# A change to a kernel

A Trainium2 kernel in Tile. Each change is traced through the code before it is run; then its result is given, and at the end why.

## The inputs

From the reference program:

~~~python
D_MODEL = 2048
BATCH = 1
SEQ = 256
DEPTH = 2
MIX_WIDTH = D_MODEL
ATTN_WIDTH = MIX_WIDTH // 2
RWKV_WIDTH = MIX_WIDTH - ATTN_WIDTH
HEAD_DIM = 64
ATTN_HEADS = ATTN_WIDTH // HEAD_DIM
ATTN_KV_HEADS = 4
ATTN_GROUP = ATTN_HEADS // ATTN_KV_HEADS
KV_WIDTH = ATTN_KV_HEADS * HEAD_DIM
WINDOW = 128
ATTN_BLOCK = WINDOW
ROPE_THETA = 10000.0
RWKV_HEAD = 64
RWKV_HEADS = RWKV_WIDTH // RWKV_HEAD
DECAY_LORA = max(32, int(round(1.8 * RWKV_WIDTH ** 0.5 / 32)) * 32)
AAA_LORA = max(32, int(round(1.8 * RWKV_WIDTH ** 0.5 / 32)) * 32)
MV_LORA = max(32, int(round(1.3 * RWKV_WIDTH ** 0.5 / 32)) * 32)
GATE_LORA = max(32, int(round(0.6 * RWKV_WIDTH ** 0.8 / 32)) * 32)
RWKV_GN_EPS = 64e-5
FFN_HIDDEN = -(-8 * D_MODEL // (3 * 256)) * 256
LN_EPS = 1e-5
N_MOD = 6
DEEPNORM_ALPHA = (2.0 * DEPTH) ** 0.25
DEEPNORM_BETA = (8.0 * DEPTH) ** -0.25
ATTN_COLS = ATTN_WIDTH + 2 * KV_WIDTH
RWKV_COLS = 3 * RWKV_WIDTH + DECAY_LORA + AAA_LORA + GATE_LORA
~~~

The reference program's inputs, by name, type and shape:

~~~text
x: float32 [1, 256, 2048]
c: float32 [1, 2048]
positions: int32 [1, 256]
w_ada: float32 [2, 2048, 12288]
b_ada: float32 [2, 12288]
w_in: float32 [2, 2048, 4896]
attn_sinks: float32 [2, 16]
rwkv_mu: float32 [2, 3360]
rwkv_w0: float32 [2, 1024]
rwkv_w2: float32 [2, 64, 1024]
rwkv_a0: float32 [2, 1024]
rwkv_a2: float32 [2, 64, 1024]
rwkv_g2: float32 [2, 160, 1024]
rwkv_k_k: float32 [2, 1024]
rwkv_k_a: float32 [2, 1024]
rwkv_r_k: float32 [2, 16, 64]
rwkv_gn_w: float32 [2, 1024]
rwkv_gn_b: float32 [2, 1024]
rwkv_v0: float32 [1, 1024]
rwkv_v1: float32 [1, 1024, 32]
rwkv_v2: float32 [1, 32, 1024]
w_out: float32 [2, 2048, 2048]
ln1_w: float32 [2, 2048]
ln1_b: float32 [2, 2048]
w_gate_up: float32 [2, 2048, 11264]
w_down: float32 [2, 5632, 2048]
ln2_w: float32 [2, 2048]
ln2_b: float32 [2, 2048]
~~~

## The kernel

This version passes the check below. Parts that the changes do not touch are left out, as marked.

~~~python
import math
from contextlib import ExitStack
import concourse.bass as bass
import concourse.tile as tile
from concourse import mybir
from concourse.masks import make_identity
from concourse._compat import with_exitstack
F32 = mybir.dt.float32
F32R = mybir.dt.float32r
I32 = mybir.dt.int32
AF = mybir.ActivationFunctionType
ALU = mybir.AluOpType
AX = mybir.AxisListType
PSUM = bass.MemoryType.PSUM
DRAM = bass.MemoryType.DRAM
P = 128
D = 2048
T = 256
L = 2
KT = D // P
F = 5632
N_IN = 4896
AW = 1024
KVW = 256
RW = 1024
NPAIR = 8
CH = 64
NCH = T // CH
R0 = AW + 2 * KVW
LORA0 = R0 + 3 * RW
THETA = 10000.0
GN_EPS = 64e-5
LN_EPS = 1e-5
ALPHA = (2.0 * L) ** 0.25
DECAY = math.exp(-0.5)
NEG = -3.0e38
TWO_PI = 2.0 * math.pi
@with_exitstack
def hybrid_trunk_kernel(
    ctx: ExitStack,
    tc: tile.TileContext,
# ... lines 42 to 45 left out
):
    nc = tc.nc
    V, S, G, PE = nc.vector, nc.scalar, nc.gpsimd, nc.tensor
    dma = nc.sync.dma_start
    const = ctx.enter_context(tc.tile_pool(name="const", bufs=1))
    lhsp = ctx.enter_context(tc.tile_pool(name="lhsp", bufs=17))
    wp = ctx.enter_context(tc.tile_pool(name="wp", bufs=2))
    adap = ctx.enter_context(tc.tile_pool(name="adap", bufs=1))
    acc_ps = ctx.enter_context(tc.tile_pool(name="acc_ps", bufs=4, space=PSUM))
    ps = ctx.enter_context(tc.tile_pool(name="ps", bufs=4, space=PSUM))
    dram = ctx.enter_context(tc.tile_pool(name="dram", bufs=1, space=DRAM))
    def bank(name="mb"):
        return ps.tile([P, 512], F32, tag="mb", name=name)
    ident = const.tile([P, P], F32, name="ident")
    make_identity(nc, ident)
    bones = const.tile([P, P], F32, name="bones")
# ... lines 62 to 64 left out
    cent = const.tile([P, P], F32, name="cent")
    V.scalar_tensor_tensor(cent, bones, -1.0 / 64, ident, ALU.mult, ALU.add)
    rmask = const.tile([P, T], F32, name="rmask")
    V.memset(rmask, 1.0)
    V.memset(rmask.rearrange("p (c s) -> p c s", s=CH)[:, :, 0:1], 0.0)
    amask = const.tile([P, P], F32, name="amask")
    G.memset(amask, 1.0)
    for r0, c0, cmp in ((64, 0, ALU.is_gt), (0, 64, ALU.is_ge), (64, 64, ALU.is_ge)):
        blk = amask[r0:r0 + 64, c0:c0 + 64]
        G.affine_select(out=blk, in_=blk, pattern=[[1, 64]], compare_op=cmp, fill=0.0,
                        base=0, channel_multiplier=-1)
    G.memset(amask[0:64, 0:64], 0.0)
    wmask = const.tile([P, 2, P], F32, name="wmask")
    G.memset(wmask, 0.0)
    G.affine_select(out=wmask[:, 0, :], in_=wmask[:, 0, :], pattern=[[1, P]],
                    compare_op=ALU.is_gt, fill=NEG, base=0, channel_multiplier=-1)
    G.affine_select(out=wmask[:, 1, :], in_=wmask[:, 1, :], pattern=[[-1, P]],
                    compare_op=ALU.is_ge, fill=NEG, base=0, channel_multiplier=1)
    tinit = const.tile([P, 8, 32], F32, name="tinit")
# ... lines 84 to 86 left out
        G.affine_select(out=blk, in_=blk, pattern=[[-4, 8], [1, 32]], compare_op=ALU.is_equal,
                        fill=0.0, base=-q, channel_multiplier=0)
    mhalf = const.tile([P, 8], F32, name="mhalf")
    G.memset(mhalf, -0.5)
    PC = {}
    par = [const.tile([P, 2, P], F32, name=f"par{l}") for l in range(L)]
    DN = 27 + 8 * 6
    der = [const.tile([P, DN], F32, name=f"der{l}") for l in range(L)]
    mods = [const.tile([P, 6 * KT], F32, name=f"mods{l}") for l in range(L)]
    nsink = [const.tile([P, 16], F32, name=f"nsink{l}") for l in range(L)]
    with tc.tile_pool(name="setup", bufs=1) as sp:
        for l in range(L):
            prow = sp.tile([P, 2, P], F32, tag="prow", name=f"prow{l}")
# ... lines 100 to 122 left out
            V.tensor_copy(par[l].rearrange("p a b -> p (a b)"), pt[:, 0:2 * P])
    def prm(l, nm, i, n=1):
        o = PC[nm] + i
        return par[l][:, o // P, o % P:o % P + n]
    DO = {"omu": 0, "w0h": 27, "a0h": 35, "kah": 43, "okah": 51, "v0h": 59, "kkh": 67}
    def drv(l, nm, i, n=1):
        return der[l][:, DO[nm] + i:DO[nm] + i + n]
    for l in range(L):
# ... lines 131 to 139 left out
    cond = const.tile([P, KT], F32, name="cond")
    dma(cond, c.rearrange("b (p j) -> (b p) j", j=KT))
    S.activation(cond, cond, AF.Silu)
    cosk = const.tile([P, 2, 32], F32, name="cosk")
    sink_ = const.tile([P, 2, 32], F32, name="sink_")
    cosq = const.tile([P, 2, 32], F32, name="cosq")
    sinq = const.tile([P, 2, 32], F32, name="sinq")
    with tc.tile_pool(name="rope", bufs=1) as rp:
        import numpy as np
        inv = (np.float32(THETA) ** (-np.arange(0, 64, 2, dtype=np.float32) / np.float32(64))).astype(np.float32)
        invt = rp.tile([P, 32], F32, name="invt")
        for i in range(32):
            G.memset(invt[:, i:i + 1], float(inv[i]))
        posi = rp.tile([P, 2], I32, name="posi")
        dma(posi, positions.rearrange("b (t p) -> p (b t)", p=P), allow_slow_non_contiguous=True)
        posf = rp.tile([P, 2], F32, name="posf")
        V.tensor_copy(posf, posi)
        ang = rp.tile([P, 2, 32], F32, name="ang")
        for t in range(2):
            V.tensor_scalar_mul(ang[:, t, :], invt, posf[:, t:t + 1])
        kf = rp.tile([P, 2, 32], F32, name="kf")
# ... lines 161 to 166 left out
        for cc in (c1, c2, c3):
            V.scalar_tensor_tensor(ang, kf, -cc, ang, ALU.mult, ALU.add)
        lim = 3.1415925
        rc = rp.tile([P, 2, 32], F32, name="rc")
        V.tensor_scalar_add(rc, ang, math.pi / 2)
        wrap = rp.tile([P, 2, 32], F32, name="wrap")
# ... lines 173 to 180 left out
    def ada_steps(l, mod, half):
        src = w_ada[l].rearrange("(p j) n -> p j n", j=KT)
        n0 = mod * D + half * 1024
        acc = adap.tile([P, 1024], F32, tag="aacc", name="aacc")
        for j in range(KT):
            t = adap.tile([P, 1024], F32, tag="ast", name="ast", bufs=3)
            dma(t, src[:, j, n0:n0 + 1024])
            if j == 0:
                V.tensor_scalar_mul(acc, t, cond[:, 0:1])
            else:
                V.scalar_tensor_tensor(acc, t, cond[:, j:j + 1], acc, ALU.mult, ALU.add)
            yield
        col = mod * KT + half * 8
        for q in range(2):
            b = bank()
            for i in range(4):
                PE.transpose(b[:, i * P:(i + 1) * P], acc[:, (4 * q + i) * P:(4 * q + i + 1) * P], ident)
            V.reduce_sum(mods[l][:, col + 4 * q:col + 4 * q + 4], b.rearrange("p (i k) -> p i k", k=P), axis=AX.X)
        m = mods[l][:, col:col + 8]
        V.scalar_tensor_tensor(m, m, 1.0 if mod in (1, 4) else 0.0, prm(l, "b_ada", col, 8), ALU.add, ALU.add)
        yield
    def ada_all(units):
        for u in units:
            yield from ada_steps(*u)
    def halves(l, *ms):
        return [(l, m, h) for m in ms for h in (0, 1)]
    for _ in ada_all([(0, 1, 0), (0, 0, 0), (0, 1, 1), (0, 0, 1)]):
        pass
    ada_rest = ada_all(halves(0, 2, 4, 3, 5) + halves(1, 1, 0, 2, 4, 3, 5))
    def pump(n=1):
        for _ in range(n):
            next(ada_rest, None)
    def md(l, mod, kt, n=1):
        return mods[l][:, mod * KT + kt:mod * KT + kt + n]
    def split_lhs(name="lh"):
        return lhsp.tile([P, 2, T], F32R, tag="lhs", name=name)
    def make_u(pool, xt, scale, bias):
        us = []
        for k2 in range(KT // 2):
            b = bank().rearrange("p (k t) -> p k t", k=2)
            for i in range(2):
                for t in range(2):
                    PE.transpose(b[:, i, t * P:(t + 1) * P], xt[t][:, (2 * k2 + i) * P:(2 * k2 + i + 1) * P], ident)
            for i in range(2):
                kt = 2 * k2 + i
                uf = pool.tile([P, T], F32, tag="uf", name="uf", bufs=2)
                S.activation(uf, b[:, i, :], AF.Identity, bias=bias(kt), scale=scale(kt))
                u = split_lhs("u")
                V.tensor_copy(u[:, 0, :], uf)
                V.tensor_tensor(u[:, 1, :], uf, u[:, 0, :].bitcast(F32), ALU.subtract)
                us.append(u)
        return us
    def stream(srcs, W, kts, lhs, pieces, banks, first=True, last=True, pump_every=1):
        nk = max(1, 2048 // W)
        nk = 1 << (nk.bit_length() - 1)
        no = max(1, 1024 // W)
        n = len(kts)
        for i0 in range(0, n, nk):
            m = min(nk, n - i0)
            raw = wp.tile([P, 2048], F32, tag="raw", name="raw", bufs=3)
            rv = raw[:, 0:m * W].rearrange("p (k w) -> p k w", w=W)
            for dst, src in srcs(rv, kts[i0], m):
                dma(dst, src)
            for o0 in range(0, m, no):
                mo = min(no, m - o0)
                hi = wp.tile([P, 1024], F32R, tag="hi", name="hi", bufs=3)
                lo = wp.tile([P, 1024], F32R, tag="lo", name="lo", bufs=2)
                fl = raw[:, o0 * W:(o0 + mo) * W]
                S.copy(hi[:, 0:mo * W], fl)
                V.tensor_tensor(lo[:, 0:mo * W], fl, hi[:, 0:mo * W].bitcast(F32), ALU.subtract)
                for o in range(mo):
                    i = i0 + o0 + o
                    lt = lhs[i]
                    st, sp_ = first and i == 0, last and i == n - 1
                    for t in range(2):
                        xh, xl = lt[:, 0, t * P:(t + 1) * P], lt[:, 1, t * P:(t + 1) * P]
                        for q, (c0, w) in enumerate(pieces):
                            bt = banks[t][q][:, 0:w]
                            PE.matmul(bt, lhsT=xh, rhs=hi[:, o * W + c0:o * W + c0 + w], start=st, stop=False)
                            PE.matmul(bt, lhsT=xh, rhs=lo[:, o * W + c0:o * W + c0 + w], start=False, stop=False)
                        for q, (c0, w) in enumerate(pieces):
                            bt = banks[t][q][:, 0:w]
                            PE.matmul(bt, lhsT=xl, rhs=hi[:, o * W + c0:o * W + c0 + w], start=False, stop=sp_)
                pump(pump_every)
    def acc_banks(n):
        return [[acc_ps.tile([P, 512], F32, tag="acc", name="acc") for _ in range(n)] for _ in range(2)]
    def cols(w, c0, width):
        wv = w.rearrange("(k p) n -> p k n", p=P)
        def f(rv, k0, m):
            return [(rv, wv[:, k0:k0 + m, c0:c0 + width])]
        return f
    yd = dram.tile([L, NPAIR, P, T], F32, name="yd")
    vfirst = dram.tile([NPAIR, P, T], F32, name="vfirst")
    x1d = dram.tile([2, P, D], F32, name="x1d")
    def shift_mix(l, xs, src, ci, rows=P):
        S.activation(xs, src, AF.Copy, scale=drv(l, "omu", ci)[0:rows])
        V.scalar_tensor_tensor(xs[:, 1:T], src[:, 0:T - 1], prm(l, "mu", ci)[0:rows], xs[:, 1:T], ALU.mult, ALU.add)
    def split_y(y):
        yl = split_lhs("yl")
        S.copy(yl[:, 0, :], y)
        V.tensor_tensor(yl[:, 1, :], y, yl[:, 0, :].bitcast(F32), ALU.subtract)
        return yl
    def mixer(l, us, mixp, env):
        ys = [None] * KT
        pb = mixp
        pa_cm = tc.tile_pool(name=f"pre{l}", bufs=1, reuse_waits="tile")
        pa = pa_cm.__enter__()
        bk = acc_banks(1)
        stream(cols(w_in[l], LORA0, 288), 288, list(range(KT)), us, [(0, 288)], bk)
        stl = [pa.tile([P, 512], F32, tag="stg", name="stg", bufs=2) for _ in range(2)]
        for t in range(2):
            S.copy(stl[t][:, 0:288], bk[t][0][:, 0:288])
        xwa = pa.tile([P, T], F32, name="xwa")
        gda = pb.tile([P, T], F32, name="gda")
        gdb = pb.tile([32, T], F32, name="gdb")
        twd = pa.tile([P, T], F32, name="twd")
# ... lines 297 to 308 left out
        vx = pa.tile([P, NPAIR, CH + T], F32, name="vx")
# ... lines 310 to 312 left out
        for q in range(2):
            stv = [pa.tile([P, 512], F32, tag="stg", name="stg", bufs=2) for _ in range(2)]
# ... lines 315 to 327 left out
        if l > 0:
            v1t = pa.tile([P, NPAIR, 32], F32, name="v1t")
            dma(v1t, rwkv_v1[l - 1].rearrange("(q p) n -> p q n", p=P))
            hv = twd[64:96, :]
            b = bank()
            for p in range(NPAIR):
                PE.matmul(b[64:96, 0:T], lhsT=v1t[:, p, :], rhs=vx[:, p, CH:], start=(p == 0), stop=(p == NPAIR - 1))
            S.copy(hv, b[64:96, 0:T])
            for p2 in range(4):
                b = bank()
                v2t = pa.tile([P, T], F32, tag="w2a2", name="v2t", bufs=2)
                dma(v2t[64:96, :], rwkv_v2[l - 1, :, p2 * T:(p2 + 1) * T])
                for i in range(2):
                    p = 2 * p2 + i
                    PE.matmul(b[:, i * T:(i + 1) * T], lhsT=v2t[64:96, i * P:(i + 1) * P], rhs=hv, start=True, stop=True)
                for i in range(2):
                    p = 2 * p2 + i
                    gt = pa.tile([P, T], F32, tag="t_tha", name="gt", bufs=2)
                    S.activation(gt, b[:, i * T:(i + 1) * T], AF.Tanh, scale=0.5, bias=drv(l, "v0h", p))
                    vf = pa.tile([P, T], F32, tag="t_e2", name="vf", bufs=2)
                    dma(vf, vfirst[p])
                    V.tensor_sub(vf, vf, vx[:, p, CH:])
                    V.scalar_tensor_tensor(vf, gt, 1.0, vf, ALU.add, ALU.mult)
                    V.scalar_tensor_tensor(vx[:, p, CH:], vf, 0.5, vx[:, p, CH:], ALU.mult, ALU.add)
        wrk = w_in[l][:, R0:R0 + 2 * RW].rearrange("(k p) (s n) -> p k s n", p=P, s=2)
        deferred = []
        for g in range(4):
            gsl = slice(g * T, (g + 1) * T)
            w2a2 = pa.tile([P, T], F32, tag="w2a2", name="w2a2", bufs=2)
            dma(w2a2[0:64, :], rwkv_w2[l, :, gsl])
            dma(w2a2[64:128, :], rwkv_a2[l, :, gsl])
            g2a = pb.tile([P, T], F32, tag="g2a", name="g2a", bufs=2)
            dma(g2a, rwkv_g2[l, 0:P, gsl])
            g2b = pb.tile([32, T], F32, tag="g2b", name="g2b", bufs=1)
            dma(g2b, rwkv_g2[l, P:P + 32, gsl])
            bk = acc_banks(1)
            def rk_cols(rv, k0, m, g=g):
                return [(rv[:, :, s * 256:(s + 1) * 256], wrk[:, k0:k0 + m, s, g * 256:(g + 1) * 256]) for s in range(2)]
            stream(rk_cols, 512, list(range(KT)), us, [(0, 512)], bk)
            stg = [pa.tile([P, 512], F32, tag="stg", name="stg", bufs=2) for _ in range(2)]
            for t in range(2):
                S.copy(stg[t][:, 0:512], bk[t][0])
            zb, ab, ssb, bnb = bank("zb"), bank("ab"), None, None
            for i in range(2):
                p = 2 * g + i
                PE.matmul(zb[:, i * T:(i + 1) * T], lhsT=w2a2[0:64, i * P:(i + 1) * P], rhs=twd[0:64, :], start=True, stop=True)
            for i in range(2):
                p = 2 * g + i
                PE.matmul(ab[:, i * T:(i + 1) * T], lhsT=w2a2[64:128, i * P:(i + 1) * P], rhs=xwa[64:128, :],
                          start=True, stop=True)
            st = {}
            nscr = dram.tile([2, 2, NCH, 2, 32, 32], F32, tag="nscr", name="nscr", bufs=2)
            tscr = dram.tile([2, 2, NCH, 2, 32, 32], F32, tag="tscr", name="tscr", bufs=2)
            for i in range(2):
# ... lines 382 to 387 left out
                xr = pa.tile([P, T], F32, tag="t_xr", name="xr", bufs=2)
                xk = pa.tile([P, T], F32, tag="t_xk", name="xk", bufs=2)
                shift_mix(l, xk, tb[:, T:2 * T], 8 + p)
                shift_mix(l, xr, tb[:, 0:T], p)
                lw = pa.tile([P, T], F32, tag="t_s", name="lw", bufs=3)
                S.activation(lw, zb[:, i * T:(i + 1) * T], AF.Tanh, scale=0.5, bias=drv(l, "w0h", p))
                tha = pa.tile([P, T], F32, tag="t_tha", name="tha", bufs=2)
                S.activation(tha, ab[:, i * T:(i + 1) * T], AF.Tanh, scale=0.5, bias=drv(l, "a0h", p))
                V.tensor_scalar(lw, lw, -0.5 * DECAY, -0.5 * DECAY, ALU.mult, ALU.add)
                V.tensor_tensor_scan(lw, rmask, lw, 0.0, ALU.mult, ALU.add)
                lwv = lw.rearrange("p (c s) -> p c s", s=CH)
                e1 = pb.tile([P, NCH, CH + 1], F32, tag="e1", name="e1", bufs=3)
                V.memset(e1[:, :, 0:1], 1.0)
                S.activation(e1[:, :, 1:CH + 1], lwv, AF.Exp)
                e2 = pa.tile([P, T], F32, tag="t_e2", name="e2", bufs=2)
                S.activation(e2, lw, AF.Exp, scale=-1.0)
                e2v = e2.rearrange("p (c s) -> p c s", s=CH)
                kkn = pa.tile([P, T], F32, tag="t_kkn", name="kkn", bufs=2)
# ... lines 406 to 410 left out
                rs = pb.tile([64, NCH, 2], F32, tag="rs", name="rs", bufs=4)
                rsf = rs.rearrange("p c h -> p (c h)")
                V.tensor_scalar_max(rsf, ssb[0:64, 0:2 * NCH], 1e-24)
                V.reciprocal(rsf, rsf)
                xkv = xk.rearrange("p (c s) -> p c s", s=CH)
                ar = pb.tile([P, NCH, 2 * CH], F32, tag="ar", name="ar", bufs=3)
                bkc = pa.tile([P, NCH, 2 * CH], F32, tag="bkc", name="bkc", bufs=2)
                V.scalar_tensor_tensor(ar[:, :, 0:CH], xkv, drv(l, "kkh", p), e1[:, :, 0:CH], ALU.mult, ALU.mult)
                kb2 = pa.tile([P, T], F32, tag="t_kkn", name="kb2", bufs=2)
                V.tensor_scalar(kb2, tha, prm(l, "k_k", p), prm(l, "k_k", p), ALU.mult, ALU.add)
                V.tensor_mul(kb2, kb2, xk)
                V.tensor_mul(bkc[:, :, 0:CH], kb2.rearrange("p (c s) -> p c s", s=CH), e2v)
                kp = pa.tile([P, T], F32, tag="t_s", name="kp", bufs=3)
                V.tensor_scalar(kp, tha, drv(l, "kah", p), drv(l, "okah", p), ALU.mult, ALU.add)
                V.tensor_mul(kp, kp, xk)
                V.tensor_mul(bkc[:, :, CH:], kp.rearrange("p (c s) -> p c s", s=CH), e2v)
                V.tensor_mul(ar[:, :, CH:], xr.rearrange("p (c s) -> p c s", s=CH), e1[:, :, 1:CH + 1])
                am, nn = [], []
                for h in range(2):
                    hs = slice(64 * h, 64 * h + 64)
                    aa = bank("aa")
                    for cc in range(NCH):
                        PE.matmul(aa[:, cc * P:(cc + 1) * P], lhsT=bkc[hs, cc, :], rhs=ar[hs, cc, :], start=True, stop=True)
                    aav = aa.rearrange("p (c s) -> p c s", s=P)
                    n_ = pb.tile([64, NCH, CH], F32, tag="nn", name="nn", bufs=4)
                    V.tensor_mul(n_, aav[0:64, :, 0:CH], rs[:, :, h:h + 1].to_broadcast([64, NCH, CH]))
                    a_ = pb.tile([P, NCH, P], F32, tag=f"am{h}", name="am", bufs=3)
                    V.tensor_mul(a_, aav, amask.unsqueeze(1).to_broadcast([P, NCH, P]))
                    for b_ in range(2):
                        dma(nscr[i, h, :, b_].rearrange("c s t -> s c t"),
                            n_[32 * b_:32 * b_ + 32, :, 32 * b_:32 * b_ + 32])
                    am.append(a_)
                    nn.append(n_)
                V.scalar_tensor_tensor(xr, xr, prm(l, "r_k", p), kp, ALU.mult, ALU.mult)
                bnb = bank("bnb")
                PE.matmul(bnb[:, 0:T], lhsT=bones, rhs=xr, start=True, stop=True)
                bv = pb.tile([P, T], F32, tag="bv", name="bv", bufs=3)
                V.tensor_mul(bv, bnb[:, 0:T], vx[:, p, CH:])
                V.tensor_mul(bkc, bkc, e1[:, :, CH:CH + 1].to_broadcast([P, NCH, P]))
                kb = bank("kb")
                for cc in range(NCH):
                    PE.transpose(kb[:, cc * P:(cc + 1) * P], bkc[:, cc, :], ident)
                bkt = pb.tile([P, NCH, P], F32, tag="bkt", name="bkt", bufs=3)
                S.copy(bkt.rearrange("p c s -> p (c s)"), kb)
                vb = bank("vb")
                for cc in range(NCH):
                    PE.matmul(vb[:, cc * P:(cc + 1) * P], lhsT=vx[:, p, cc * CH:cc * CH + P], rhs=cent,
                              start=True, stop=True)
                uv = pb.tile([P, NCH, P], F32, tag="uv", name="uv", bufs=3)
                S.copy(uv.rearrange("p c s -> p (c s)"), vb)
                st[i] = dict(ar=ar, e1=e1, am=am, nn=nn, bv=bv, bkt=bkt, uv=uv, rs=rs, p=p)
            if g == 3:
                pa_cm.__exit__(None, None, None)
            nb = pb.tile([P, 32, 32], F32, tag="nb", name="nb", bufs=1)
            ns = nscr.rearrange("a h c b s t -> (a h c b) (s t)")
            for q in range(4):
                dma(nb[32 * q:32 * q + 32].rearrange("p s t -> p (s t)"), ns)
            tt = pb.tile([P, 8, 32], F32, tag="ttl", name="ttl", bufs=1)
            G.tensor_copy(tt, tinit)
            for s in range(31):
                cm, w = s // 4 + 1, 31 - s
                tmp = pb.tile([P, 8, 31], F32, tag="tmp", name="tmp", bufs=1)
                V.tensor_tensor(tmp[:, 0:cm, 0:w], nb[:, s:s + 1, s + 1:].to_broadcast([P, cm, w]),
                                tt[:, 0:cm, s:s + 1].to_broadcast([P, cm, w]), ALU.mult)
                V.tensor_add(tt[:, 0:cm, s + 1:], tt[:, 0:cm, s + 1:], tmp[:, 0:cm, 0:w])
            tv = tscr.rearrange("a h c b (k q) t -> q (a h c b) k t", q=4)
            for q in range(4):
                dma(tv[q], tt[32 * q:32 * q + 32])
            for i in range(2):
                tm = pb.tile([64, 2 * NCH, CH], F32, tag="tm", name="tm", bufs=2)
                G.memset(tm[32:64, :, 0:32], 0.0)
                for b_ in range(2):
                    dma(tm[32 * b_:32 * b_ + 32, :, 32 * b_:32 * b_ + 32],
                        tscr[i, :, :, b_].rearrange("h c s t -> s (h c) t"))
                t1 = pb.tile([32, 2 * NCH, 32], F32, tag="t1", name="t1", bufs=1)
                V.transpose(t1, tm[0:32, :, 0:32])
                m1 = bank("m1")
                for h in range(2):
                    for cc in range(NCH):
                        e = h * NCH + cc
                        PE.matmul(m1[32:64, e * 32:(e + 1) * 32], lhsT=st[i]["nn"][h][0:32, cc, 32:64], rhs=t1[:, e, :],
                                  start=True, stop=True)
                m1s = pb.tile([64, 2 * NCH, 32], F32, tag="m1s", name="m1s", bufs=1)
                V.tensor_copy(m1s[32:64].rearrange("p e s -> p (e s)"), m1[32:64, 0:T])
                m2 = bank("m2")
                for e in range(2 * NCH):
                    PE.matmul(m2[0:32, e * 32:(e + 1) * 32], lhsT=m1s[32:64, e, :], rhs=tm[32:64, e, 32:64],
                              start=True, stop=True)
                V.tensor_copy(tm[0:32, :, 32:64], m2[0:32, 0:T].rearrange("p (e s) -> p e s", s=32))
                st[i]["tm"] = tm
            os_ = pb.tile([P, 2, 2 * P], F32, tag="os", name="os_", bufs=1)
            sb = [None, None]
            for cc in range(NCH):
                xb = bank("xb")
# ... lines 505 to 513 left out
                xs = pb.tile([64, 2 * P], F32, tag="xs", name="xs", bufs=2)
# ... lines 515 to 522 left out
                    V.tensor_mul(st[i]["uv"][0:64, cc, :].rearrange("p (h s) -> p h s", s=CH),
                                 ub[0:64, i * P:(i + 1) * P].rearrange("p (h s) -> p h s", s=CH),
                                 st[i]["rs"][:, cc, :].unsqueeze(2).to_broadcast([64, 2, CH]))
# ... lines 526 to 545 left out
                if cc < NCH - 1:
                    for i in range(2):
                        s_ = st[i]
                        el = s_["e1"][:, cc, CH:CH + 1]
                        sn = pb.tile([P, P], F32, tag=f"st{i}", name="sn", bufs=2)
                        if cc > 0:
                            se = pb.tile([P, P], F32, tag=f"se{i}", name="se", bufs=1)
# ... lines 553 to 561 left out
            gb = bank("gb")
            for i in range(2):
                p = 2 * g + i
                PE.matmul(gb[:, i * T:(i + 1) * T], lhsT=g2a[:, i * P:(i + 1) * P], rhs=gda, start=True, stop=False)
                PE.matmul(gb[:, i * T:(i + 1) * T], lhsT=g2b[:, i * P:(i + 1) * P], rhs=gdb, start=False, stop=True)
            osf = os_.rearrange("p c n -> p (c n)")
            sq = pb.tile([P, 4 * P], F32, tag="sq", name="sq", bufs=1)
            S.activation(sq, osf, AF.Square)
            vr = pb.tile([P, 8], F32, tag="vr", name="vr", bufs=1)
# ... lines 571 to 580 left out
            for i in range(2):
                p = 2 * g + i
                yt = pb.tile([P, T], F32, tag="yt", name="yt", bufs=2)
                y = yt
                S.activation(y, oc[:, i * T:(i + 1) * T], AF.Identity, scale=prm(l, "gn_w", p), bias=prm(l, "gn_b", p))
                V.tensor_add(y, y, st[i]["bv"])
                V.tensor_mul(y, y, gb[:, i * T:(i + 1) * T])
                if g < 3:
# ... lines 589 to 591 left out
        with tc.tile_pool(name=f"att{l}", bufs=1, reuse_waits="tile") as pt:
            qT = pt.tile([P, NPAIR, T], F32, name="qT")
            kT = pt.tile([P, 4, T], F32, name="kT")
            vt = pt.tile([P, 2, KVW], F32, name="vt")
            wa = w_in[l].rearrange("(k p) n -> p k n", p=P)
            def a_cols(rv, k0, m):
                return [(rv[:, :, 0:512], wa[:, k0:k0 + m, AW:AW + 512]), (rv[:, :, 512:1024], wa[:, k0:k0 + m, 0:512])]
            def rope(src, dst, nh, cs, sn, t, dup):
                n = nh * 64
                a = pt.tile([P, 512], F32, tag="ra", name="ra", bufs=1)
                b = pt.tile([P, 512], F32, tag="rb", name="rb", bufs=1)
# ... lines 603 to 612 left out
            def do_q(banks_q, q0):
                qr = [pt.tile([P, 512], F32, tag="qr", name="qr", bufs=2) for _ in range(2)]
                for t in range(2):
                    rope(banks_q[t], qr[t].rearrange("p (h u d) -> p h u d", u=1, d=64), 8, cosq, sinq, t, 1)
                for i2 in range(2):
                    b = bank()
                    for i in range(2):
                        for t in range(2):
                            PE.transpose(b[:, i * T + t * P:i * T + (t + 1) * P],
                                         qr[t][:, (2 * i2 + i) * P:(2 * i2 + i + 1) * P], ident)
                    S.copy(qT[:, q0 + 2 * i2:q0 + 2 * i2 + 2, :].rearrange("p a t -> p (a t)"), b)
            bk = acc_banks(2)
            stream(a_cols, 1024, list(range(KT)), us, [(0, 512), (512, 512)], bk)
            kr = [pt.tile([P, 512], F32, tag="qr", name="kr", bufs=2) for _ in range(2)]
# ... lines 627 to 640 left out
            for kv in range(4):
                mx = pt.tile([P, 8], F32, tag="mx", name="mx", bufs=2)
                pp = {}
                sb_ = {}
                for par_ in range(2):
# ... lines 646 to 654 left out
                    for n in (1, 0):
                        w = P * (n + 1)
                        for j in range(2):
                            pr = pt.tile([P, w], F32, tag=f"pr{n}", name="pr", bufs=5)
# ... lines 659 to 663 left out
                nm = pt.tile([P, 8], F32, tag="nm", name="nm", bufs=2)
                es = pt.tile([P, 8], F32, tag="es", name="es", bufs=2)
                den = pt.tile([P, 8], F32, tag="den", name="den", bufs=2)
# ... lines 667 to 682 left out
                for h in range(4):
# ... lines 684 to 687 left out
                    pts[h] = pt.tile([P, 3 * P], F32, tag="pts", name="pts", bufs=3)
# ... lines 689 to 702 left out
            for p in range(6):
                yf = pt.tile([P, T], F32, tag="yf", name="yf", bufs=1)
                dma(yf, yd[l, p])
                ys[8 + p] = split_y(yf)
        return ys
    def bcast_row(dst, l, mod):
        for q in range(4):
            b = bank()
            for i in range(4):
                PE.matmul(b[:, i * P:(i + 1) * P], lhsT=md(l, mod, 4 * q + i).to_broadcast([P, P]), rhs=ident,
                          start=True, stop=True)
            S.copy(dst[:, q * 512:(q + 1) * 512], b)
    def norm_stats(fp, z, t):
        stt = fp.tile([P, 4, 6], F32, tag="bst", name="bst", bufs=2)
        for q in range(4):
            V.bn_stats(stt[:, q, :], z[:, t, q * 512:(q + 1) * 512])
        mv = fp.tile([P, 2], F32, tag="bmv", name="bmv", bufs=2)
        V.bn_aggr(mv, stt.rearrange("p a b -> p (a b)"))
        rs = fp.tile([P, 2], F32, tag="brs", name="brs", bufs=2)
# ... lines 722 to 727 left out
    def ab_cols(fp, l, wn, bn_, l2, scm, shm):
        a = fp.tile([P, KT], F32, tag="aco", name="aco", bufs=1)
        b = fp.tile([P, KT], F32, tag="bco", name="bco", bufs=1)
        V.tensor_mul(a, prm(l, wn, 0, KT), md(l2, scm, 0, KT))
        V.tensor_mul(b, prm(l, bn_, 0, KT), md(l2, scm, 0, KT))
        V.tensor_add(b, b, md(l2, shm, 0, KT))
        return a, b
    def channel(l, ys, fp):
        z = fp.tile([P, 2, D], F32, name="z")
        gtb = fp.tile([P, D], F32, tag="gt", name="gtb")
        bcast_row(gtb, l, 2)
        for n in range(2):
            bk = acc_banks(2)
            stream(cols(w_out[l], n * 1024, 1024), 1024, list(range(KT)), ys, [(0, 512), (512, 512)], bk)
            for t in range(2):
                for q in range(2):
                    o = n * 1024 + q * 512
                    xt = fp.tile([P, 512], F32, tag="xres", name="xres", bufs=2)
# ... lines 746 to 756 left out
        lw = fp.tile([P, D], F32, tag="lnw", name="lnw", bufs=2)
        dma(lw, ln1_w[l:l + 1, :].to_broadcast([P, D]))
        lb = fp.tile([P, D], F32, tag="lnw", name="lnb", bufs=2)
# ... lines 760 to 766 left out
        gtf = fp.tile([P, D], F32, tag="gt", name="gtf")
        wg = w_gate_up[l].rearrange("(k p) (s n) -> p k s n", p=P, s=2)
        first = True
        for lo_g, hi_g in ((0, 6), (6, 11)):
            hts = []
            for f in range(lo_g, hi_g):
                def gu(rv, k0, m, f=f):
                    return [(rv[:, :, s * 512:(s + 1) * 512], wg[:, k0:k0 + m, s, f * 512:(f + 1) * 512]) for s in range(2)]
                bk = acc_banks(2)
                stream(gu, 1024, list(range(KT)), us, [(0, 512), (512, 512)], bk)
                hh = []
                for t in range(2):
                    sg = fp.tile([P, 512], F32, tag="sg", name="sg", bufs=2)
# ... lines 780 to 782 left out
                for k2 in range(2):
# ... lines 784 to 788 left out
                    ht = fp.tile([P, 2, 2 * T], F32R, tag="ht", name="ht", bufs=12)
# ... lines 790 to 795 left out
            for n in range(2):
# ... lines 797 to 799 left out
                for t in range(2):
                    for q in range(2):
                        o = n * 1024 + q * 512
                        zq = z[:, t, o:o + 512]
                        tp = fp.tile([P, 512], F32, tag="xres", name="tp", bufs=2)
# ... lines 805 to 809 left out
        lw = fp.tile([P, D], F32, tag="lnw", name="lnw", bufs=2)
        dma(lw, ln2_w[l:l + 1, :].to_broadcast([P, D]))
        lb = fp.tile([P, D], F32, tag="lnw", name="lnb", bufs=2)
# ... lines 813 to 828 left out
    with tc.tile_pool(name="xin", bufs=1) as xp:
        xt = xp.tile([P, 2, D], F32, name="xt")
        dma(xt, x[0].rearrange("(t p) d -> p t d", p=P))
        us = make_u(xp, [xt[:, 0, :], xt[:, 1, :]], lambda kt: md(0, 1, kt), lambda kt: md(0, 0, kt))
    for l in range(L):
        with tc.tile_pool(name=f"mix{l}", bufs=1, reuse_waits="tile") as mp:
            ys = mixer(l, us, mp, None)
        with tc.tile_pool(name=f"ffn{l}", bufs=1, reuse_waits="tile") as fp:
            us = channel(l, ys, fp)
_INS = ["x", "c", "positions", "w_ada", "b_ada", "w_in", "attn_sinks", "rwkv_mu", "rwkv_w0", "rwkv_w2",
        "rwkv_a0", "rwkv_a2", "rwkv_g2", "rwkv_k_k", "rwkv_k_a", "rwkv_r_k", "rwkv_gn_w", "rwkv_gn_b",
        "rwkv_v0", "rwkv_v1", "rwkv_v2", "w_out", "ln1_w", "ln1_b", "w_gate_up", "w_down", "ln2_w", "ln2_b"]
_OUTS = [((1, T, D), "float32")]
def kernel(**inputs):
# ... lines 843 to 849 left out
    for name in _INS:
        a = _np.ascontiguousarray(inputs[name])
        arrays[f"in_{name}_dram"] = a
        args.append(nc.dram_tensor(f"in_{name}_dram", a.shape, _mybir.dt.from_np(a.dtype), kind="ExternalInput").ap())
    for i, (shape, dtype) in enumerate(_OUTS):
        dt = _mybir.dt.from_np(_np.dtype(dtype))
        args.append(nc.dram_tensor(f"out_{i}_dram", shape, dt, kind="ExternalOutput").ap())
# ... lines 857 to 862 left out
~~~

## The check

Each version is built for the chip and then run in the instruction-level simulator with its race detector on. The run must end, and the outputs must be finite and agree with the reference within bounds. A version can fail by a data race, a semaphore race, a deadlock, NaN or inf, wrong values, a read of memory that it has not written, or a refusal by the build. The simulator fills memory that was never written with NaN and refuses most reads of bytes that still belong to an earlier tile. Tile gives a tile its slot at its first write; tiles of one tag take their slots in the order in which the code first writes them, while other ready work may be reordered; a deadlock over slots is found when the kernel is built. The race detector takes semaphore waits and drains, with what follows from them, as order. Queue order serves between TensorE's matmuls and transposes, except in the row-tile case below; on another engine it does not order a compute instruction's write after an earlier compute instruction's read, whatever the distance. It also counts as data races, when nothing orders them, two engines on one PSUM bank and 32-partition quadrant, reads included; two matmuls from different row tiles of one tiling mode into one bank and quadrant; and two Pool instructions in which different Q7 cores both read or both write the same 16 partitions, the cores being counted from each operand's start partition. A wait on an engine's compute instruction covers its earlier compute instructions. Most reads of SBUF or PSUM bytes last written under another tensor's name are refused, padding included.

## Change 1, to the kernel above

~~~diff
--- before.py
+++ after.py
@@ -183,7 +183,7 @@
         n0 = mod * D + half * 1024
         acc = adap.tile([P, 1024], F32, tag="aacc", name="aacc")
         for j in range(KT):
-            t = adap.tile([P, 1024], F32, tag="ast", name="ast", bufs=3)
+            t = adap.tile([P, 1024], F32, tag="ast", name="ast", bufs=2)
             dma(t, src[:, j, n0:n0 + 1024])
             if j == 0:
                 V.tensor_scalar_mul(acc, t, cond[:, 0:1])
@@ -199,16 +199,25 @@
         m = mods[l][:, col:col + 8]
         V.scalar_tensor_tensor(m, m, 1.0 if mod in (1, 4) else 0.0, prm(l, "b_ada", col, 8), ALU.add, ALU.add)
         yield
+    done = set()
     def ada_all(units):
         for u in units:
             yield from ada_steps(*u)
+            done.add(u)
+    def need(l, *ms):
+        for m in ms:
+            while (l, m, 0) not in done or (l, m, 1) not in done:
+                next(ada_rest)
     def halves(l, *ms):
         return [(l, m, h) for m in ms for h in (0, 1)]
     for _ in ada_all([(0, 1, 0), (0, 0, 0), (0, 1, 1), (0, 0, 1)]):
         pass
     ada_rest = ada_all(halves(0, 2, 4, 3, 5) + halves(1, 1, 0, 2, 4, 3, 5))
-    def pump(n=1):
-        for _ in range(n):
+    pace = [0.0, 0.0]
+    def pump():
+        pace[1] += pace[0]
+        while pace[1] >= 1.0:
+            pace[1] -= 1.0
             next(ada_rest, None)
     def md(l, mod, kt, n=1):
         return mods[l][:, mod * KT + kt:mod * KT + kt + n]
@@ -230,38 +239,32 @@
                 V.tensor_tensor(u[:, 1, :], uf, u[:, 0, :].bitcast(F32), ALU.subtract)
                 us.append(u)
         return us
-    def stream(srcs, W, kts, lhs, pieces, banks, first=True, last=True, pump_every=1):
-        nk = max(1, 2048 // W)
-        nk = 1 << (nk.bit_length() - 1)
+    def stream(srcs, W, kts, lhs, pieces, banks, first=True, last=True):
         no = max(1, 1024 // W)
         n = len(kts)
-        for i0 in range(0, n, nk):
-            m = min(nk, n - i0)
-            raw = wp.tile([P, 2048], F32, tag="raw", name="raw", bufs=3)
-            rv = raw[:, 0:m * W].rearrange("p (k w) -> p k w", w=W)
-            for dst, src in srcs(rv, kts[i0], m):
+        for i0 in range(0, n, no):
+            m = min(no, n - i0)
+            raw = wp.tile([P, 1024], F32, tag="raw", name="raw", bufs=5)
+            for dst, src in srcs(raw[:, 0:m * W].rearrange("p (k w) -> p k w", w=W), kts[i0], m):
                 dma(dst, src)
-            for o0 in range(0, m, no):
-                mo = min(no, m - o0)
-                hi = wp.tile([P, 1024], F32R, tag="hi", name="hi", bufs=3)
-                lo = wp.tile([P, 1024], F32R, tag="lo", name="lo", bufs=2)
-                fl = raw[:, o0 * W:(o0 + mo) * W]
-                S.copy(hi[:, 0:mo * W], fl)
-                V.tensor_tensor(lo[:, 0:mo * W], fl, hi[:, 0:mo * W].bitcast(F32), ALU.subtract)
-                for o in range(mo):
-                    i = i0 + o0 + o
-                    lt = lhs[i]
-                    st, sp_ = first and i == 0, last and i == n - 1
-                    for t in range(2):
-                        xh, xl = lt[:, 0, t * P:(t + 1) * P], lt[:, 1, t * P:(t + 1) * P]
-                        for q, (c0, w) in enumerate(pieces):
-                            bt = banks[t][q][:, 0:w]
-                            PE.matmul(bt, lhsT=xh, rhs=hi[:, o * W + c0:o * W + c0 + w], start=st, stop=False)
-                            PE.matmul(bt, lhsT=xh, rhs=lo[:, o * W + c0:o * W + c0 + w], start=False, stop=False)
-                        for q, (c0, w) in enumerate(pieces):
-                            bt = banks[t][q][:, 0:w]
-                            PE.matmul(bt, lhsT=xl, rhs=hi[:, o * W + c0:o * W + c0 + w], start=False, stop=sp_)
-                pump(pump_every)
+            hi = wp.tile([P, 1024], F32R, tag="hi", name="hi", bufs=3)
+            lo = wp.tile([P, 1024], F32R, tag="lo", name="lo", bufs=2)
+            fl = raw[:, 0:m * W]
+            S.copy(hi[:, 0:m * W], fl)
+            V.tensor_tensor(lo[:, 0:m * W], fl, hi[:, 0:m * W].bitcast(F32), ALU.subtract)
+            for o in range(m):
+                lt = lhs[i0 + o]
+                st, sp_ = first and i0 + o == 0, last and i0 + o == n - 1
+                for t in range(2):
+                    xh, xl = lt[:, 0, t * P:(t + 1) * P], lt[:, 1, t * P:(t + 1) * P]
+                    for q, (c0, w) in enumerate(pieces):
+                        bt = banks[t][q][:, 0:w]
+                        PE.matmul(bt, lhsT=xh, rhs=hi[:, o * W + c0:o * W + c0 + w], start=st, stop=False)
+                        PE.matmul(bt, lhsT=xh, rhs=lo[:, o * W + c0:o * W + c0 + w], start=False, stop=False)
+                    for q, (c0, w) in enumerate(pieces):
+                        bt = banks[t][q][:, 0:w]
+                        PE.matmul(bt, lhsT=xl, rhs=hi[:, o * W + c0:o * W + c0 + w], start=False, stop=sp_)
+            pump()
     def acc_banks(n):
         return [[acc_ps.tile([P, 512], F32, tag="acc", name="acc") for _ in range(n)] for _ in range(2)]
     def cols(w, c0, width):
@@ -326,7 +329,7 @@
                     if l == 0:
                         dma(vfirst[p], vx[:, p, CH:])
         if l > 0:
-            v1t = pa.tile([P, NPAIR, 32], F32, name="v1t")
+            v1t = pa.tile([P, NPAIR, 32], F32, tag="w2a2", name="v1t", bufs=1)
             dma(v1t, rwkv_v1[l - 1].rearrange("(q p) n -> p q n", p=P))
             hv = twd[64:96, :]
             b = bank()
@@ -335,7 +338,7 @@
             S.copy(hv, b[64:96, 0:T])
             for p2 in range(4):
                 b = bank()
-                v2t = pa.tile([P, T], F32, tag="w2a2", name="v2t", bufs=2)
+                v2t = pa.tile([P, T], F32, tag="w2a2", name="v2t", bufs=1)
                 dma(v2t[64:96, :], rwkv_v2[l - 1, :, p2 * T:(p2 + 1) * T])
                 for i in range(2):
                     p = 2 * p2 + i
@@ -350,24 +353,21 @@
                     V.scalar_tensor_tensor(vf, gt, 1.0, vf, ALU.add, ALU.mult)
                     V.scalar_tensor_tensor(vx[:, p, CH:], vf, 0.5, vx[:, p, CH:], ALU.mult, ALU.add)
         wrk = w_in[l][:, R0:R0 + 2 * RW].rearrange("(k p) (s n) -> p k s n", p=P, s=2)
-        deferred = []
-        for g in range(4):
-            gsl = slice(g * T, (g + 1) * T)
-            w2a2 = pa.tile([P, T], F32, tag="w2a2", name="w2a2", bufs=2)
-            dma(w2a2[0:64, :], rwkv_w2[l, :, gsl])
-            dma(w2a2[64:128, :], rwkv_a2[l, :, gsl])
-            g2a = pb.tile([P, T], F32, tag="g2a", name="g2a", bufs=2)
-            dma(g2a, rwkv_g2[l, 0:P, gsl])
-            g2b = pb.tile([32, T], F32, tag="g2b", name="g2b", bufs=1)
-            dma(g2b, rwkv_g2[l, P:P + 32, gsl])
+        def project(g):
             bk = acc_banks(1)
-            def rk_cols(rv, k0, m, g=g):
+            def rk_cols(rv, k0, m):
                 return [(rv[:, :, s * 256:(s + 1) * 256], wrk[:, k0:k0 + m, s, g * 256:(g + 1) * 256]) for s in range(2)]
             stream(rk_cols, 512, list(range(KT)), us, [(0, 512)], bk)
             stg = [pa.tile([P, 512], F32, tag="stg", name="stg", bufs=2) for _ in range(2)]
             for t in range(2):
                 S.copy(stg[t][:, 0:512], bk[t][0])
-            zb, ab, ssb, bnb = bank("zb"), bank("ab"), None, None
+            return stg
+        def prepare(g, stg):
+            gsl = slice(g * T, (g + 1) * T)
+            w2a2 = pa.tile([P, T], F32, tag="w2a2", name="w2a2", bufs=1)
+            dma(w2a2[0:64, :], rwkv_w2[l, :, gsl])
+            dma(w2a2[64:128, :], rwkv_a2[l, :, gsl])
+            zb, ab = bank("zb"), bank("ab")
             for i in range(2):
                 p = 2 * g + i
                 PE.matmul(zb[:, i * T:(i + 1) * T], lhsT=w2a2[0:64, i * P:(i + 1) * P], rhs=twd[0:64, :], start=True, stop=True)
@@ -376,8 +376,7 @@
                 PE.matmul(ab[:, i * T:(i + 1) * T], lhsT=w2a2[64:128, i * P:(i + 1) * P], rhs=xwa[64:128, :],
                           start=True, stop=True)
             st = {}
-            nscr = dram.tile([2, 2, NCH, 2, 32, 32], F32, tag="nscr", name="nscr", bufs=2)
-            tscr = dram.tile([2, 2, NCH, 2, 32, 32], F32, tag="tscr", name="tscr", bufs=2)
+            nscr = dram.tile([2, 2, NCH, CH, CH], F32, tag="nscr", name="nscr", bufs=3)
             for i in range(2):
                 p = 2 * g + i
                 tb = bank("tb")
@@ -396,9 +395,11 @@
                 V.tensor_scalar(lw, lw, -0.5 * DECAY, -0.5 * DECAY, ALU.mult, ALU.add)
                 V.tensor_tensor_scan(lw, rmask, lw, 0.0, ALU.mult, ALU.add)
                 lwv = lw.rearrange("p (c s) -> p c s", s=CH)
-                e1 = pb.tile([P, NCH, CH + 1], F32, tag="e1", name="e1", bufs=3)
+                e1 = pa.tile([P, NCH, CH + 1], F32, tag="e1", name="e1", bufs=2)
                 V.memset(e1[:, :, 0:1], 1.0)
                 S.activation(e1[:, :, 1:CH + 1], lwv, AF.Exp)
+                el = pb.tile([P, NCH, 1], F32, tag="el", name="el", bufs=4)
+                G.tensor_copy(el, e1[:, :, CH:CH + 1])
                 e2 = pa.tile([P, T], F32, tag="t_e2", name="e2", bufs=2)
                 S.activation(e2, lw, AF.Exp, scale=-1.0)
                 e2v = e2.rearrange("p (c s) -> p c s", s=CH)
@@ -413,7 +414,7 @@
                 V.tensor_scalar_max(rsf, ssb[0:64, 0:2 * NCH], 1e-24)
                 V.reciprocal(rsf, rsf)
                 xkv = xk.rearrange("p (c s) -> p c s", s=CH)
-                ar = pb.tile([P, NCH, 2 * CH], F32, tag="ar", name="ar", bufs=3)
+                ar = pb.tile([P, NCH, 2 * CH], F32, tag="ar", name="ar", bufs=4)
                 bkc = pa.tile([P, NCH, 2 * CH], F32, tag="bkc", name="bkc", bufs=2)
                 V.scalar_tensor_tensor(ar[:, :, 0:CH], xkv, drv(l, "kkh", p), e1[:, :, 0:CH], ALU.mult, ALU.mult)
                 kb2 = pa.tile([P, T], F32, tag="t_kkn", name="kb2", bufs=2)
@@ -425,46 +426,48 @@
                 V.tensor_mul(kp, kp, xk)
                 V.tensor_mul(bkc[:, :, CH:], kp.rearrange("p (c s) -> p c s", s=CH), e2v)
                 V.tensor_mul(ar[:, :, CH:], xr.rearrange("p (c s) -> p c s", s=CH), e1[:, :, 1:CH + 1])
-                am, nn = [], []
+                am = []
                 for h in range(2):
                     hs = slice(64 * h, 64 * h + 64)
                     aa = bank("aa")
                     for cc in range(NCH):
                         PE.matmul(aa[:, cc * P:(cc + 1) * P], lhsT=bkc[hs, cc, :], rhs=ar[hs, cc, :], start=True, stop=True)
                     aav = aa.rearrange("p (c s) -> p c s", s=P)
-                    n_ = pb.tile([64, NCH, CH], F32, tag="nn", name="nn", bufs=4)
+                    n_ = pa.tile([64, NCH, CH], F32, tag="nn", name="nn", bufs=2)
                     V.tensor_mul(n_, aav[0:64, :, 0:CH], rs[:, :, h:h + 1].to_broadcast([64, NCH, CH]))
-                    a_ = pb.tile([P, NCH, P], F32, tag=f"am{h}", name="am", bufs=3)
+                    a_ = pb.tile([P, NCH, P], F32, tag=f"am{h}", name="am", bufs=4)
                     V.tensor_mul(a_, aav, amask.unsqueeze(1).to_broadcast([P, NCH, P]))
-                    for b_ in range(2):
-                        dma(nscr[i, h, :, b_].rearrange("c s t -> s c t"),
-                            n_[32 * b_:32 * b_ + 32, :, 32 * b_:32 * b_ + 32])
+                    dma(nscr[i, h].rearrange("c s t -> s c t"), n_)
                     am.append(a_)
-                    nn.append(n_)
                 V.scalar_tensor_tensor(xr, xr, prm(l, "r_k", p), kp, ALU.mult, ALU.mult)
                 bnb = bank("bnb")
                 PE.matmul(bnb[:, 0:T], lhsT=bones, rhs=xr, start=True, stop=True)
-                bv = pb.tile([P, T], F32, tag="bv", name="bv", bufs=3)
+                bv = pb.tile([P, T], F32, tag="bv", name="bv", bufs=4)
                 V.tensor_mul(bv, bnb[:, 0:T], vx[:, p, CH:])
                 V.tensor_mul(bkc, bkc, e1[:, :, CH:CH + 1].to_broadcast([P, NCH, P]))
                 kb = bank("kb")
                 for cc in range(NCH):
                     PE.transpose(kb[:, cc * P:(cc + 1) * P], bkc[:, cc, :], ident)
-                bkt = pb.tile([P, NCH, P], F32, tag="bkt", name="bkt", bufs=3)
+                bkt = pb.tile([P, NCH, P], F32, tag="bkt", name="bkt", bufs=4)
                 S.copy(bkt.rearrange("p c s -> p (c s)"), kb)
                 vb = bank("vb")
                 for cc in range(NCH):
                     PE.matmul(vb[:, cc * P:(cc + 1) * P], lhsT=vx[:, p, cc * CH:cc * CH + P], rhs=cent,
                               start=True, stop=True)
-                uv = pb.tile([P, NCH, P], F32, tag="uv", name="uv", bufs=3)
+                uv = pb.tile([P, NCH, P], F32, tag="uv", name="uv", bufs=4)
                 S.copy(uv.rearrange("p c s -> p (c s)"), vb)
-                st[i] = dict(ar=ar, e1=e1, am=am, nn=nn, bv=bv, bkt=bkt, uv=uv, rs=rs, p=p)
-            if g == 3:
-                pa_cm.__exit__(None, None, None)
+                st[i] = dict(ar=ar, el=el, am=am, bv=bv, bkt=bkt, uv=uv, rs=rs, p=p)
+            return st, nscr
+        def invert(g, st, nscr):
             nb = pb.tile([P, 32, 32], F32, tag="nb", name="nb", bufs=1)
-            ns = nscr.rearrange("a h c b s t -> (a h c b) (s t)")
+            ns = nscr.rearrange("a h c s t -> (a h c) s t")
             for q in range(4):
-                dma(nb[32 * q:32 * q + 32].rearrange("p s t -> p (s t)"), ns)
+                for b_ in range(2):
+                    o = 32 * q + 16 * b_
+                    dma(nb[o:o + 16], ns[:, 32 * b_:32 * b_ + 32, 32 * b_:32 * b_ + 32])
+            nn = pb.tile([32, 4 * NCH, 32], F32, tag="nno", name="nno", bufs=1)
+            dma(nn, ns[:, 0:32, 32:64].rearrange("e s t -> s e t"))
+            tscr = dram.tile([2, 2, 2, NCH, 32, 32], F32, tag="tscr", name="tscr", bufs=2)
             tt = pb.tile([P, 8, 32], F32, tag="ttl", name="ttl", bufs=1)
             G.tensor_copy(tt, tinit)
             for s in range(31):
@@ -473,24 +476,24 @@
                 V.tensor_tensor(tmp[:, 0:cm, 0:w], nb[:, s:s + 1, s + 1:].to_broadcast([P, cm, w]),
                                 tt[:, 0:cm, s:s + 1].to_broadcast([P, cm, w]), ALU.mult)
                 V.tensor_add(tt[:, 0:cm, s + 1:], tt[:, 0:cm, s + 1:], tmp[:, 0:cm, 0:w])
-            tv = tscr.rearrange("a h c b (k q) t -> q (a h c b) k t", q=4)
+            tv = tscr.rearrange("b a h c (k q) t -> q (b a h c) k t", q=4)
             for q in range(4):
                 dma(tv[q], tt[32 * q:32 * q + 32])
             for i in range(2):
-                tm = pb.tile([64, 2 * NCH, CH], F32, tag="tm", name="tm", bufs=2)
+                tm = pb.tile([64, 2 * NCH, CH], F32, tag=f"tm{i}", name="tm", bufs=1)
                 G.memset(tm[32:64, :, 0:32], 0.0)
                 for b_ in range(2):
                     dma(tm[32 * b_:32 * b_ + 32, :, 32 * b_:32 * b_ + 32],
-                        tscr[i, :, :, b_].rearrange("h c s t -> s (h c) t"))
-                t1 = pb.tile([32, 2 * NCH, 32], F32, tag="t1", name="t1", bufs=1)
+                        tscr[b_, i].rearrange("h c s t -> s (h c) t"))
+                m1s = pb.tile([64, 2 * NCH, 32], F32, tag="m1s", name="m1s", bufs=1)
+                t1 = m1s[0:32]
                 V.transpose(t1, tm[0:32, :, 0:32])
                 m1 = bank("m1")
                 for h in range(2):
                     for cc in range(NCH):
                         e = h * NCH + cc
-                        PE.matmul(m1[32:64, e * 32:(e + 1) * 32], lhsT=st[i]["nn"][h][0:32, cc, 32:64], rhs=t1[:, e, :],
+                        PE.matmul(m1[32:64, e * 32:(e + 1) * 32], lhsT=nn[:, (2 * i + h) * NCH + cc, :], rhs=t1[:, e, :],
                                   start=True, stop=True)
-                m1s = pb.tile([64, 2 * NCH, 32], F32, tag="m1s", name="m1s", bufs=1)
                 V.tensor_copy(m1s[32:64].rearrange("p e s -> p (e s)"), m1[32:64, 0:T])
                 m2 = bank("m2")
                 for e in range(2 * NCH):
@@ -498,6 +501,7 @@
                               start=True, stop=True)
                 V.tensor_copy(tm[0:32, :, 32:64], m2[0:32, 0:T].rearrange("p (e s) -> p e s", s=32))
                 st[i]["tm"] = tm
+        def recur(g, st):
             os_ = pb.tile([P, 2, 2 * P], F32, tag="os", name="os_", bufs=1)
             sb = [None, None]
             for cc in range(NCH):
@@ -546,7 +550,7 @@
                 if cc < NCH - 1:
                     for i in range(2):
                         s_ = st[i]
-                        el = s_["e1"][:, cc, CH:CH + 1]
+                        el = s_["el"][:, cc, :]
                         sn = pb.tile([P, P], F32, tag=f"st{i}", name="sn", bufs=2)
                         if cc > 0:
                             se = pb.tile([P, P], F32, tag=f"se{i}", name="se", bufs=1)
@@ -559,6 +563,11 @@
                             else:
                                 V.tensor_copy(sn[hs, hs], db[hs, i * CH:(i + 1) * CH])
                         sb[i] = sn
+            gsl = slice(g * T, (g + 1) * T)
+            g2a = pb.tile([P, T], F32, tag="g2a", name="g2a", bufs=1)
+            dma(g2a, rwkv_g2[l, 0:P, gsl])
+            g2b = pb.tile([32, T], F32, tag="g2b", name="g2b", bufs=1)
+            dma(g2b, rwkv_g2[l, P:P + 32, gsl])
             gb = bank("gb")
             for i in range(2):
                 p = 2 * g + i
@@ -580,7 +589,7 @@
                                  sq[:, (2 * c2 + i) * P:(2 * c2 + i + 1) * P], ident)
             for i in range(2):
                 p = 2 * g + i
-                yt = pb.tile([P, T], F32, tag="yt", name="yt", bufs=2)
+                yt = pb.tile([P, T], F32, tag="yt", name="yt", bufs=1)
                 y = yt
                 S.activation(y, oc[:, i * T:(i + 1) * T], AF.Identity, scale=prm(l, "gn_w", p), bias=prm(l, "gn_b", p))
                 V.tensor_add(y, y, st[i]["bv"])
@@ -589,6 +598,16 @@
                     dma(yd[l, p], y)
                 else:
                     ys[8 + p] = split_y(y)
+        sts = []
+        for g in range(4):
+            stg = project(g)
+            sts.append(prepare(g, stg))
+            if g == 3:
+                pa_cm.__exit__(None, None, None)
+            if g > 0:
+                recur(g - 1, sts[g - 1][0])
+            invert(g, *sts[g])
+        recur(3, sts[3][0])
         with tc.tile_pool(name=f"att{l}", bufs=1, reuse_waits="tile") as pt:
             qT = pt.tile([P, NPAIR, T], F32, name="qT")
             kT = pt.tile([P, 4, T], F32, name="kT")
@@ -831,6 +850,7 @@
         dma(xt, x[0].rearrange("(t p) d -> p t d", p=P))
         us = make_u(xp, [xt[:, 0, :], xt[:, 1, :]], lambda kt: md(0, 1, kt), lambda kt: md(0, 0, kt))
     for l in range(L):
+        pace[0] = 1.0
         with tc.tile_pool(name=f"mix{l}", bufs=1, reuse_waits="tile") as mp:
             ys = mixer(l, us, mp, None)
         with tc.tile_pool(name=f"ffn{l}", bufs=1, reuse_waits="tile") as fp:
~~~

### Trace

1. Hunks in order.
- `ada_steps`: `ast` bufs 3→2.
- `done`, `need` and `pace` added; `pump()` loses its argument.
- `stream`: `raw` becomes [P, 1024] with bufs 5; one loop of `no` k-tiles; `pump_every` gone.
- `v1t`, `v2t`, `w2a2` share tag `w2a2` with bufs 1.
- The group loop splits into `project`, `prepare`, `invert`, `recur`.
- `nscr` is [2,2,4,64,64] with bufs 3. `e1` and `nn` move to `pa`. `el` is new in `pb`. `ar`, `am0`, `am1`, `bv`, `bkt`, `uv` get bufs 4.
- `nb` is loaded in (b a h c) row order; `nno` is new; `tscr` is reordered; `tm{i}` has bufs 1; `t1` becomes `m1s[0:32]`.
- `g2a` and `yt` have bufs 1. The driver runs recur(g-1) between prepare(g) and invert(g).

2. `ast` with two slots: each `dma(t, ...)` waits for the vector instruction that read the tile two back. Closed.

3. Is every modulation still written before it is read? `need` has no printed caller, so pumping alone must suffice. A unit takes 16+1 = 17 nexts. With `pace[0] = 1.0`, each `pump()` goes 0→1→0 and makes exactly one next.
- The width-288 stream formerly pumped twice per four k-tiles, 8 in all; now `no` = 3 gives groups 3,3,3,3,3,1, so 6. Width 512 gives 8 before and after; width 1024 gives 16.
- Layer 0 mixer: 6 + 32 (four `rk_cols`) + 16 (`a_cols`) = 54 from printed calls. `bcast_row(gtb, l, 2)` needs 2·17 = 34.
- `w_out` adds 32, giving 86. If the channel takes modulations 4 and 3 after that, 6·17 = 102 are needed. The v stream calls and the second q stream are in omitted lines. The printed [P,512] `stv` in two trips and the remaining 512 q columns fit 8+8+8 more, giving 110. The old code would have had 112, so the change costs two nexts against a margin of eight. Only the 288 stream altered its count. The exact read point is in the omitted part of `channel`.

4. `stream` indices: W = 288 fills 864 of 1024 columns; W = 512 and 1024 fill 1024. `fl = raw[:, 0:m * W]`, `hi` offset `o * W + c0`, and `lt = lhs[i0 + o]` agree. First trip `i0 + o == 0` starts; the last `n - 1` stops. For the final 288 group m = 1, so only the 288 columns loaded are read. Whether an omitted call passes `pump_every` is not visible.

5. Tag `w2a2` with one slot: `v1t` is 8·32 = 256 floats, equal to [P, T]. Its last readers are the `b[64:96, 0:T]` matmuls, after which `v2t` may be written. `v2t` is written and read only on 64:96. `w2a2` loads 0:64 and 64:128, both before `zb` and `ab` use them. No holder waits on a later tile of the tag, so no cycle arises.

6. Lifetimes under the driver order: prepare(0), invert(0), prepare(1), recur(0), invert(1), prepare(2), recur(1), and at the end prepare(3), exit of `pa`, recur(2), invert(3), recur(3).
- `ar`, `am0`, `am1`, `bv`, `bkt`, `uv`, `rs`, `el`: two per group, four slots. prepare(2) needs group 0's slots, last read in recur(0), which is earlier in code.
- `tm0`/`tm1`, one slot each: invert(1) writes after recur(0). Had invert stood before recur(g-1), this would have been a cycle; the driver has `recur(g - 1, ...)` first.
- `nb`, `nno`, `ttl`, `m1s` begin and end inside `invert`.
- `e1` and `nn` in `pa`: two slots, read within `prepare` and by the DMA to `nscr`.

7. Does anything after `pa_cm.__exit__` still name a `pa` tile? The state dictionary holds `ar, el, am, bv, bkt, uv, rs, p` and later `tm`: all `pb`. The printed e1 use became `s_["el"][:, cc, :]`, still [P, 1]. Omitted lines of `recur` could use another key, which cannot be decided here.

8. `el`: `G.tensor_copy(el, e1[:, :, CH:CH + 1])` copies [128,4,1] SBUF to SBUF, legal on GpSimd. Column 64 comes from the Exp activation just above, so Tile makes the copy wait for it. Among the Pool neighbours are the `tt` copy and the `tm[32:64]` memset, whose cores are counted from another start partition. These write different tiles, and the memset reads nothing. Each of the `tt` and `el` copies starts at partition 0, so their cores coincide. No shared bytes remain.

9. `invert` layout. `ns` is [16,64,64]. For q and b_, `nb[32q+16b_ : +16]` takes the diagonal block: eight DMAs fill rows 0, 16, ..., 112 upward, all 128. Rows within a quadrant run (b a h c). `tscr` is [b,a,h,c,32,32] and `tv[q]` is [32,8,32] in the same (b a h c) order, with (k q) matching `tinit`'s 4k+q. `tscr[b_, i]` gives [32, 8, 32] with e = h·4+cc. Correct.

10. `nn` from `ns[:, 0:32, 32:64]`, [32,16,32], indexed `(2 * i + h) * NCH + cc`: for i=1, h=1, cc=3 this is 15. It equals the former `nn[h][0:32, cc, 32:64]`. All 64 rows and columns of each `n_` are stored, so nothing unwritten is fetched. The DMA reads depend on the four (i, h) writes to the same DRAM tile.

11. `t1 = m1s[0:32]`: the transpose writes partitions 0:32, the later copy writes 32:64, and the m2 matmuls read 32:64. These are disjoint halves of one name. For i = 1 the slot waits until i = 0's matmuls finish. Contraction partitions are 0:32 on both m1 operands and 32:64 on both m2 operands; m1 and m2 are separate banks.

12. `lhs` has 17 slots: 16 `us` plus `ys[14]`; `ys[15]` waits for a `us` tile, freed only after the attention streams later in code. With `yt` at one slot, i=1's `yt` waits only for `split_y` of i=0, which has slot 17. It is then held until attention frees `us[0]`, and no attention line needs `yt`, while `gb` has been read before the split. Other ready work may pass, so no cycle.

13. Space per partition: `pb` +3088, `pa` +2080 in layer 1 and +3104 in layer 0 (which has no `v1t`), `raw` −4096, `ast` −4096, before small padding. Usage falls.

14. PSUM: in `prepare`, `zb` and `ab` stay live with one or two shorter banks, and `stream` runs before them in `project`, so pumped `bank()` calls find no long holder. `recur` allocates its banks after `prepare` has drained its own.

15. Forecast: no fault follows from the printed lines. The riskiest new access is the single-slot `tm{i}` across the skewed groups, closed by `recur(g - 1, sts[g - 1][0])` standing before `invert(g, *sts[g])`. The remaining doubt lies in the omitted calls and keys.

Verdict before the run: it passes the check (chance of passing: 85 in 100).

### Result

The version passed the check.

## Why change 1 passed

A near version deadlocked:

~~~text
DeadlockException: Deadlock detected!
Tile tm_2231 (needed by I-2232, InstMemset from kernel.py::484) is waiting for a slot of tag 'tm0' of pool 'mix0' (bufs=1); all of that tag's slots are held by tm_1693.
Tile tm_2257 (needed by I-2258, InstMemset from kernel.py::484) is waiting for a slot of tag 'tm1' of pool 'mix0' (bufs=1); all of that tag's slots are held by tm_1719.
Tile sn_2391 (needed by I-2394, InstMemset from kernel.py::560) is waiting for a slot of tag 'st0' of pool 'mix0' (bufs=2); all of that tag's slots are held by sn_2309, sn_2348.
[cut]
~~~

From that version to this one:

~~~diff
--- before.py
+++ after.py
@@ -605,7 +605,7 @@
             if g == 3:
                 pa_cm.__exit__(None, None, None)
-            invert(g, *sts[g])
             if g > 0:
                 recur(g - 1, sts[g - 1][0])
+            invert(g, *sts[g])
         recur(3, sts[3][0])
         with tc.tile_pool(name=f"att{l}", bufs=1, reuse_waits="tile") as pt:
~~~

The place most easily broken is the single slot per `tm` tag: `tm = pb.tile([64, 2 * NCH, CH], F32, tag=f"tm{i}", name="tm", bufs=1)`. `invert(g)` stores the tile in `st[i]["tm"]`, and it serves that group's `recur`. A group's tile must therefore be done with before the next group's memset takes the slot.

The driver keeps this: `recur(g - 1, sts[g - 1][0])` stands before `invert(g, *sts[g])`.

The near version had these two swapped. Its message shows the result: tm_2231 and tm_2257 each need the slot of `tm0` or `tm1`, held by tm_1693 and tm_1719. `recur(0)` cannot free them. Its `xb` bank is of tag `mb`, and tiles of a tag are first written in code order, so it comes after `m1` of `invert(1)`, which needs the new `tm`. This second link is likely, since the message is cut. It fits the waiting `sn_2391`: `sn` is first written by a memset that needs no bank, so two ran ahead and the third found both `st0` slots held.

The deciding rule, slots per tag and first writes in code order, comes from the check's statement of Tile and from the message. The deadlock was found while building, so no program reached a chip.

The trace in hindsight. The forecast was right. Step 6 decided it: it named the swapped order as a cycle and quoted the driver line that prevents it, as the near version's run shows.

The recounted figures hold: 6 against 8 pumps, 54, 86, 102, and 3088 and, in layer 1, 2080 bytes.

Step 3's 110 rests on unseen stream calls and on the unseen read point in `channel`; step 7 rests on the unseen keys in `recur`. Step 8 closes on "No shared bytes remain", while the check's rule speaks of partitions; that was a guess at its scope. The pass shows only that none of the three led to a fault that the check reports; it confirms neither the 110 nor the scope, and it says nothing of the chip.

To carry over. When a group loop is split into phases and skewed, check for each one-slot tag that the previous group's last reader stands before the next group's first write in code. Follow shared bank tags too, since their code order can hold that reader back.
